# A change to a kernel

A Trainium2 kernel in raw Bass. Each change is traced through the code before it is run; then its result is given, and at the end why.

## The inputs

From the reference program:

~~~python
D_MODEL = 1024
BATCH = 1
SEQ = 1024
DEPTH = 1
DEC_BATCH = 1
DEC_SEQ = 32
PAST_LEN = 128
CHUNK = 64
HEAD_DIM = 64
D_CONV = D_MODEL // 2
CONV_W = 3
SWA_HEADS = 8
SWA_KV = 2
WINDOW = 128
DSA_HEADS = 8
DSA_KV = 2
TOPK_MAX = 256
IDX_HEADS = 4
IDX_DIM = 64
QBLK = 128
D_FF = 2816
FFN_CONV_W = 3
EPS = 1e-6
NEG = -1e30
SCALE = HEAD_DIM ** -0.5
IDX_SCALE = IDX_DIM ** -0.5
SPLIT_SIZES = [D_CONV, D_CONV, D_CONV,
               SWA_HEADS * HEAD_DIM, SWA_KV * HEAD_DIM, SWA_KV * HEAD_DIM,
               DSA_HEADS * HEAD_DIM, DSA_KV * HEAD_DIM, DSA_KV * HEAD_DIM,
               IDX_HEADS * IDX_DIM, IDX_DIM, IDX_HEADS,
               D_MODEL, D_MODEL, D_MODEL]
SPLIT_POINTS = [int(v) for v in np.cumsum(SPLIT_SIZES)[:-1]]
P_IN = int(sum(SPLIT_SIZES))
kernel_name = 'hybrid_streaming_encoder_step'
_drawn_inputs = setup_inputs
def setup_inputs(seed: int = 0) -> dict:
    key = jax.random.key(seed)
    ks = jax.random.split(key, 24)
    def nrm(k, shape, scale):
        return jax.random.normal(k, shape, jnp.float32) * scale
    swa_cache = min(WINDOW, PAST_LEN)
    return {
        'x_prompt': nrm(ks[0], (BATCH, SEQ, D_MODEL), 1.0),
        'x_sample': nrm(ks[1], (DEC_BATCH, DEC_SEQ, D_MODEL), 1.0),
        'state_conv_a': nrm(ks[2], (DEPTH, DEC_BATCH, CONV_W - 1, D_CONV), 0.5),
        'cache_swa_k': nrm(ks[3], (DEPTH, DEC_BATCH, swa_cache, SWA_KV, HEAD_DIM), 1.0),
        'cache_swa_v': nrm(ks[4], (DEPTH, DEC_BATCH, swa_cache, SWA_KV, HEAD_DIM), 1.0),
        'cache_dsa_k': nrm(ks[5], (DEPTH, DEC_BATCH, PAST_LEN, DSA_KV, HEAD_DIM), 1.0),
        'cache_dsa_v': nrm(ks[6], (DEPTH, DEC_BATCH, PAST_LEN, DSA_KV, HEAD_DIM), 1.0),
        'cache_idx_k': nrm(ks[7], (DEPTH, DEC_BATCH, PAST_LEN, IDX_DIM), 1.0),
        'state_ffn_conv': nrm(ks[8], (DEPTH, DEC_BATCH, FFN_CONV_W - 1, D_FF), 1.0),
        'norm_mix': 1.0 + nrm(ks[9], (DEPTH, D_MODEL), 0.1),
        'w_in': nrm(ks[10], (DEPTH, D_MODEL, P_IN), D_MODEL ** -0.5),
        'conv_a': nrm(ks[11], (DEPTH, CONV_W, D_CONV), 0.5),
        'w_a_out': nrm(ks[12], (DEPTH, D_CONV, D_MODEL), D_CONV ** -0.5),
        'attn_sinks': nrm(ks[13], (DEPTH, SWA_HEADS), 0.5),
        'w_swa_o': nrm(ks[14], (DEPTH, SWA_HEADS * HEAD_DIM, D_MODEL), (SWA_HEADS * HEAD_DIM) ** -0.5),
        'w_dsa_o': nrm(ks[15], (DEPTH, DSA_HEADS * HEAD_DIM, D_MODEL), (DSA_HEADS * HEAD_DIM) ** -0.5),
        'w_out': nrm(ks[16], (DEPTH, D_MODEL, D_MODEL), D_MODEL ** -0.5),
        'norm_ffn': 1.0 + nrm(ks[17], (DEPTH, D_MODEL), 0.1),
        'w_gate': nrm(ks[18], (DEPTH, D_MODEL, D_FF), D_MODEL ** -0.5),
        'w_up': nrm(ks[19], (DEPTH, D_MODEL, D_FF), D_MODEL ** -0.5),
        'conv_ffn': nrm(ks[20], (DEPTH, FFN_CONV_W, D_FF), 0.5),
        'w_down': nrm(ks[21], (DEPTH, D_FF, D_MODEL), D_FF ** -0.5),
        'norm_final': 1.0 + nrm(ks[22], (D_MODEL,), 0.1),
    }
def setup_inputs(seed=0):
    import zlib
    import numpy as np
    out = dict(_drawn_inputs(seed))
    spreads = {}
    factors = {'attn_sinks': 45.146}
    for name, (base, spread) in spreads.items():
        noise = np.random.default_rng([zlib.crc32(name.encode()), seed]).standard_normal(out[name].shape)
        drawn = base * np.exp(spread * noise) if base else spread * noise
        out[name] = __import__('jax').numpy.asarray(drawn.astype(out[name].dtype))
    for name, factor in factors.items():
        out[name] = (out[name] * factor).astype(out[name].dtype)
    return out
~~~

## The kernel

This version passes the check below. Parts that the changes do not touch are left out, as marked.

~~~python
from contextlib import ExitStack, contextmanager
import concourse.bass as bass
from concourse import mybir
ALU = mybir.AluOpType
ACT = mybir.ActivationFunctionType
F32 = mybir.dt.float32
F32R = mybir.dt.float32r
BF16 = mybir.dt.bfloat16
P = 128
D = 1024
KT = D // P
SEQ, DEC = 1024, 32
TOK = SEQ + DEC
BANK = 512
NB = 3
PIECE = TOK // NB
# ... lines 17 to 19 left out
HD = 64
NH, NKV = 8, 2
NJ = NH // NKV
# ... lines 23 to 40 left out
J_GA = J_A + 3 * CT
J_B = J_GA + KT + 2
J_WG = J_B + NJ + 2
J_GB = J_WG + KT - 2
J_C = J_GB + 2 * KT
# ... lines 46 to 59 left out
DOWN_ORDER = (Q_A11, Q_S1, Q_S2, Q_S4, Q_S3, Q_A12, Q_A22)
# ... lines 61 to 98 left out
    out, at, spent, due = {}, 0, 0.0, 0.0
    for place, weight in zip(places, weights):
        tiles, splits, ended = 0, [], None
        due += weight * scale
        last = place == places[-1]
# ... lines 104 to 121 left out
UNITS = KT // 2
# ... lines 123 to 127 left out
def pieces_of(y):
    first = 0 if y == 0 else units_before(y) // UNITS
# ... lines 130 to 133 left out
def evicted(n):
    return n // 2 + n % 2
def apart(eng):
    eng.nop(nofuse=True)
class Steps:
# ... lines 139 to 144 left out
    def wait(self, mark=None):
        back = 0 if mark is None else self.marked - mark
# ... lines 147 to 154 left out
def build(nc, ins, outs):
    with ExitStack() as ctx:
# ... lines 157 to 160 left out
        def place(name, shape, dt, units, extra=0):
            return nc.alloc_sbuf_tensor_at(name, shape, dt, offset=base + int(units * UNIT) + extra)
# ... lines 163 to 173 left out
        XR = place("x_rows_again", [P, NT + 1, D], F32, 24)
        A_HI = place("a_hi", [P, CT, TOK], F32R, 24)
        A_LO = place("a_lo", [P, CT, TOK], F32R, 28)
        QI = place("idx_q_parts", [P, IDXH, TOK], F32R, 16)
        KI = place("idx_k", [P, TOK], F32, 20)
# ... lines 179 to 188 stand in the diff
        G_LO = place("h2_lo", [P, KT, TOK], F32R, 24)
        MASK = place("key_mask", [P, SEL_COLS], F32, 34)
        MASK16 = place("key_mask_16", [P, SEL_COLS], BF16, 34)
        MASK_T = place("key_mask_copy", [P, D], BF16, 38, 14336)
        GATE0 = place("gates_round0", [P, KT, ROUNDS[0][1]], F32, 34, 2 * PACKED)
# ... lines 194 to 199 left out
        D_RAW = {d: place(f"mix{d}", [P, KH, HALF], F32, low) for d, (_, low) in D_AT.items()}
        D_HI = {d: place(f"mix{d}_hi", [P, KH, HALF], F32R, high) for d, (high, _) in D_AT.items()}
        D_LO = {d: place(f"mix{d}_lo", [P, KH, HALF], F32R, low) for d, (_, low) in D_AT.items()}
# ... lines 203 to 247 left out
        QS = place("sample_q", [P, P], F32, 38, 32768 + 640)
# ... lines 249 to 256 left out
        def quarter(name, dt, at, cols=KH * P):
# ... lines 258 to 285 left out
        def keep(name, cols, rows=P):
# ... lines 287 to 311 left out
        PS = ctx.enter_context(nc.psum_tensor("ps", [P, 8, BANK], F32))
# ... lines 313 to 317 left out
        k_lo = sem("k_lo_own")
        taken = [sem("taken0"), sem("taken1")]
# ... lines 320 to 328 left out
        staged = sem("staged")
# ... lines 330 to 332 left out
        q_hi = sem("q_hi")
        s_done, masked, negated, exp_done = sem("s_done"), sem("masked"), sem("negated"), sem("exp_done")
# ... lines 335 to 391 left out
        def group(k, rows=P):
            return PS[0:rows, NB * k:NB * k + NB, 0:PIECE]
        def tokens(ap):
            return ap.rearrange("p (b n) -> p b n", b=NB)
# ... lines 396 to 443 left out
        Y_ORDER = list(Y_BY)
        assert sorted(Y_ORDER) == sorted((*LATE_ROWS, *EARLY_ROWS)) and set(Y_ORDER[:len(LATE_ROWS)]) == set(LATE_ROWS)
        def y_banks(i):
            first = (0, 2, 6)[Y_ORDER.index(i) % 3]
# ... lines 448 to 450 left out
        def turned(i):
            first = 6 * (i % 2)
# ... lines 453 to 458 left out
        def pairs(kind, first):
            x, q, o = first
            out = []
            window = kind == "window"
            for i in (NT, *range(NT)) if window else (NT, *TILES):
                sample = i == NT
                for g in range(1 if sample else NKV):
                    for half in range(1 if sample else 2):
# ... lines 467 to 484 left out
                        out.append(dict(x=x, i=i, g=g, half=half, sample=sample, window=window, n=n,
                                        first=first_block, chunks=chunks, q=q, mask=mask, sinks=sinks, negative=negative, ub=x % 3,
# ... lines 487 to 491 left out
        WINDOW, _next = pairs("window", (0, 0, 0))
        SPARSE, _next = pairs("sparse", _next)
        for kind in (WINDOW, SPARSE):
            for r, pair in enumerate(kind):
                if pair["window"]:
# ... lines 497 to 503 left out
        def front(ps, y):
            found = [p for z, p in enumerate(ps) if z - p["ahead"] == y]
            return found[0] if found else None
        def probs_of(pair, h):
            a = pair["at"] + h * (pair["n"] + (2 if pair["window"] else 0))
# ... lines 509 to 512 left out
        def scores_of(pair, h):
            if pair["window"]:
                return PS[:, 2 * h, 0:pair["n"]]
            return PS[:, 2 * h:2 * h + 2, :].rearrange("p b n -> p (b n)")[:, 0:pair["n"]]
        def sums_bank(pair, g):
            return 6 + g if pair["window"] else 3 if pair["sample"] and g == 1 else 7
        def value_parts(a, b, high):
            parts = V_PARTS[:, a:b, :].rearrange("p t (q d) -> p t q d", d=HD)
            return parts[:, :, 0:4:3, :] if high else parts[:, :, 1:3, :]
        def attn_rows(buf, pair, g):
            n = DEC if pair["sample"] else P
            return buf[HD * g:HD * (g + 1), :, pair["i"] * P:pair["i"] * P + n]
        def attn_bank(pair, g, rows_of_group):
            r, n = HD * rows_of_group, DEC if pair["sample"] else P
# ... lines 527 to 532 stand in the diff
        R_IDX_C, R_IDX_W, R_IDX_K = 0, 1, 2
        R_B_C, R_B_V = 5, 7
        R_C_C, R_C_V = 10, 14
        TRIPLES = [(0, 4), (4, 8), (8, 9)]
        K_LAST = [(NT - 1, NT + 1)]
# ... lines 538 to 540 left out
        def idx_steps(m):
            return [(c, t) for c, (job, t) in enumerate(SLOTS) if job == m]
# ... lines 543 to 545 left out
        def _(sp):
# ... lines 547 to 571 left out
            def plain(k, src, tiles=KT, to=RAW):
                half = tiles // 2
# ... lines 574 to 583 left out
            def gate_loads(n0, gate, split):
                free_slot(n0, 0, 0)
                load(0, plain(0, columns(w_in, C_G + gate * D), to=WIN))
                sp.wait_ge(s_done, 2 * len(WINDOW))
# ... lines 588 to 634 left out
            sp.wait_ge(s_done, 2 * (len(WINDOW) + len(SPARSE)))
# ... lines 636 to 648 left out
            sp.dma_start(XR[0:DEC, NT, :], x_rows(NT)).then_inc(xr_in[NT // 2], 16)
# ... lines 650 to 657 left out
            def load_quarters(f, half):
                if f == 1:
                    sp.wait_ge(lo_ready, J_FFN + half)
                else:
                    sp.wait_ge(sums_ready, sums_before(f))
                    sp.wait_ge(q_lo_ready, products_before(f - 1) + Q_A12 + 1 if half == 0 else products_before(f))
                for dst, src in plain(half, columns(w_u if half else w_g, f * P)):
                    sp.dma_start(dst, src).then_inc(quarter_in[half], 16)
            def store_tile(f):
                if f == 0:
                    sp.wait_ge(taken[1], evicted(J_FFN + 1))
# ... lines 669 to 677 left out
            def load_halved(g, t):
# ... lines 679 to 686 left out
                for a, half in enumerate(to):
                    sp.dma_start(half, F_OUT[f, :, a * HALF:(a + 1) * HALF]).then_inc(f_in[t], 16)
            def load_pair(m):
# ... lines 690 to 693 left out
                for half in range(2):
                    if p == 0:
                        sp.wait_ge(lo_ready, J_DOWN[g - 1] + KT - 2 + half)
# ... lines 697 to 764 left out
        def _(pool):
# ... lines 766 to 776 left out
            def half(rows):
                return ss[0:rows, 3, 0:1]
            def split(n0, i, k, raw=RAW, tiles=KT):
                pool.wait_ge(hi_ready, n0 + 2 * i + k)
                nc.gpsimd.tensor_tensor(WLO[:, k, 0:tiles, :], raw[:, k, 0:tiles, :], WHI[:, k, 0:tiles, :].bitcast(F32),
                                        ALU.subtract).then_inc(lo_ready, 1)
# ... lines 783 to 788 left out
            def split_half(q, part):
# ... lines 790 to 794 left out
                nc.gpsimd.tensor_tensor(WLO[:, k, tiles, :], WIN[:, k, tiles, :], WHI[:, k, tiles, :].bitcast(F32),
                                        ALU.subtract).then_inc(lo_half if part == 0 else lo_ready, 1)
# ... lines 797 to 870 left out
            def add(j):
# ... lines 872 to 917 left out
            def weight_sums(f, part):
                n = sums_before(f)
                if part == 0:
                    for half in range(2):
                        pool.wait_ge(quarter_in[half], 32 * f)
                    pool.wait_ge(sums_ready, n)
                    pool.wait_ge(q_lo_ready, products_before(f - 1) + Q_S1 + 1)
                    nc.gpsimd.tensor_tensor(S1[:, :], A21, A22, ALU.add).then_inc(sums_ready, 1)
                    pool.wait_ge(sums_ready, n + 1)
                    nc.gpsimd.tensor_tensor(S2[:, :], S1[:, :], A11, ALU.subtract).then_inc(sums_ready, 1)
# ... lines 928 to 930 left out
                nc.gpsimd.tensor_tensor(S4[:, :], A12, S2[:, :], ALU.subtract).then_inc(sums_ready, 1)
                pool.wait_ge(product_done, products_before(f - 1) + Q_S3 + 1)
                nc.gpsimd.tensor_tensor(S3[:, :], A21, A11, ALU.subtract).then_inc(sums_ready, 1)
# ... lines 934 to 936 left out
            def pair_sums(m):
# ... lines 938 to 945 left out
                nc.gpsimd.tensor_tensor(DSUM[Q_S1][:, :], a21, a22, ALU.add).then_inc(pair_sum, 1)
# ... lines 947 to 949 left out
                nc.gpsimd.tensor_tensor(DSUM[Q_S2][:, :], DSUM[Q_S1][:, :], a11, ALU.subtract).then_inc(pair_sum, 1)
# ... lines 951 to 953 left out
                nc.gpsimd.tensor_tensor(DSUM[Q_S4][:, :], a12, DSUM[Q_S2][:, :], ALU.subtract).then_inc(pair_sum, 1)
# ... lines 955 to 958 left out
                nc.gpsimd.tensor_tensor(DSUM[Q_S3][:, :], a21, a11, ALU.subtract).then_inc(pair_sum, 1)
# ... lines 960 to 965 left out
            for f in range(1, FT):
# ... lines 967 to 977 left out
                nc.gpsimd.tensor_tensor(sample, sample, T3[:, SEQ:TOK], ALU.mult).then_inc(conv_ready, 1)
# ... lines 979 to 997 left out
        def _(pe):
# ... lines 999 to 1058 left out
            def idx_weights():
                pe.wait_ge(taken[1], 2)
                pe.wait_ge(staged, 1)
# ... lines 1062 to 1071 left out
            def idx_score(c):
                i, h = SCORED[c // IDXH], c % IDXH
                n = (i + 1) * P if i < NT else PAST + DEC
                if c == 0:
                    pe.wait_ge(rows_out, R_IDX_W + 1)
                    pe.wait_ge(staged, 3)
# ... lines 1078 to 1110 left out
            def late_gates():
                for q in range(len(LATE_GATES) * NB):
# ... lines 1113 to 1117 left out
                    for t in range(KT):
# ... lines 1119 to 1122 left out
                        if t == KT - 1:
                            last.then_inc(job_done if p == NB - 1 else piece_done, 1)
                        if t % 2 == 1:
                            yield
            def sparse_gates():
                for n in range(J_SG, J_BC):
# ... lines 1129 to 1134 left out
                    if n > J_SG:
                        pe.wait_ge(taken[(n - 1) % 2], evicted(n - 1))
# ... lines 1137 to 1161 left out
            def attention_jobs(n0, side, r_c, k_tiles):
                def cached():
                    pe.wait_ge(side_in[side], 32)
# ... lines 1165 to 1171 left out
                keys = [group_of(r_c + 1 + m, K_T, a, b) for m, (a, b) in enumerate(k_tiles)]
                r_v = r_c + 1 + len(keys)
                project(n0, 1, 0, H_HI, H_LO, between={1: cached, **{3 + 2 * m: g for m, g in enumerate(keys)}})
                pe.wait_ge(taken[1], n0 // 2 + 1)
                project(n0, 1, 1, H_HI, H_LO)
                values = [group_of(r_v + m, V_T, a, b) for m, (a, b) in enumerate(TRIPLES)]
                project(n0, 2, 0, H_HI, H_LO, between=dict(zip((0, 1, 5), values)))
                project(n0, 2, 1, H_HI, H_LO)
                pe.wait_ge(taken[0], n0 // 2 + 2)
                if side == 1:
                    fill(EARLY_UNITS[0])
# ... lines 1183 to 1189 stand in the diff
                    pe.wait_ge(masked, 2 * x)
                if pair["sample"]:
                    pe.wait_ge(staged, 5 if pair["window"] else 7)
                    for h in range(2):
                        rows = slice(HD * h, HD * (h + 1))
                        nc.tensor.matmul(scores_of(pair, h), QS[rows, :], KS[rows, :],
                                         start=True, stop=True).then_inc(s_done, 1)
# ... lines 1197 to 1208 stand in the diff
            def pt(pair, c):
                q = pair["q"] + c
                for h in range(2):
                    pe.wait_ge(probs[h], pair["x"] + 1)
                if q >= 2:
                    pe.wait_ge(pt_hi, q - 1)
                    pe.wait_ge(pt_lo, q - 1)
                for at, b in enumerate(pair["chunks"][c]):
                    rows = DEC if pair["sample"] and b == 1 else P
# ... lines 1218 to 1221 left out
            def pv(pair, c):
# ... lines 1223 to 1225 left out
                if c == 0 and pair["half"] == 0:
                    before = pair["o"] - (1 if pair["sample"] or (pair["i"], g) == (0, 0) or not pair["window"] else 2)
# ... lines 1228 to 1230 left out
                for at, b in enumerate(pair["chunks"][c]):
                    if pair["sample"]:
                        v, rows = (VC[:, :], P) if b == 0 else (VS[0:DEC, :], DEC)
# ... lines 1234 to 1237 left out
                    key = pair["first"] + b
                    end = b == pair["chunks"][-1][-1]
                    for p in (PT_HI, PT_LO):
                        last = nc.tensor.matmul(PS[:, sums_bank(pair, g),
                                                   2 * P * pair["half"]:2 * P * (pair["half"] + 1)],
                                                V_PARTS[:, key, g * P:(g + 1) * P],
                                                p[:, q % 2, 2 * P * at:2 * P * (at + 1)],
                                                start=b == 0 and p is PT_HI, stop=end and p is PT_LO)
                last.then_inc(pv_done, 1)
# ... lines 1247 to 1252 stand in the diff
                    if y + 2 < len(ps):
                        qk(ps[y + 2])
                    pt(pair, 0)
                    fill(units)
# ... lines 1257 to 1261 left out
                last = ps[-1]
                pv(last, len(last["chunks"]) - 1)
                pe.wait_ge(masked, 2 * (last["x"] + 1))
            def attend_sparse(ps):
# ... lines 1266 to 1271 stand in the diff
                        qk(ps[y + 2])
                    for c in range(len(pair["chunks"])):
                        pt(pair, c)
                        fill_sparse(y, c)
# ... lines 1276 to 1285 left out
            attention_jobs(J_B, 1, R_B_C, K_LAST)
            attend_window(WINDOW)
            pe.wait_ge(gate_out, 1 + len(LATE_GATES) * NB)
            gates(J_GB, O_HI, O_LO, o_lo, NT + 1)
            attention_jobs(J_C, 2, R_C_C, TRIPLES)
# ... lines 1291 to 1340 left out
            for f in range(1, FT):
# ... lines 1342 to 1344 left out
                elif f == 2:
                    pe.wait_ge(taken[0], evicted(J_FFN))
                    pe.wait_ge(taken[1], evicted(J_FFN + 1))
# ... lines 1348 to 1350 left out
                else:
                    pe.wait_ge(taken[0], evicted(J_FFN))
# ... lines 1353 to 1357 left out
                else:
                    pe.wait_ge(taken[1], evicted(J_FFN + 1))
# ... lines 1360 to 1368 left out
            def down_jobs(g):
                nf = DOWN_GROUPS[g]
                for j in range(KT):
# ... lines 1372 to 1377 left out
                    pe.wait_ge(taken[k], evicted(n - 2))
# ... lines 1379 to 1410 left out
            def down_pairs(s):
                for m in range(PAIRS * s, PAIRS * (s + 1)):
                    p, g = m % PAIRS, HALVED[s]
                    if p < 2:
                        pe.wait_ge(taken[p], evicted(J_DOWN[g - 1] + KT - 2 + p))
# ... lines 1416 to 1418 left out
                    if p == 0:
                        pe.wait_ge(taken[1], evicted(J_DOWN[g - 1] + KT - 1))
# ... lines 1421 to 1447 left out
            def y_rows(i):
                n, r = Y_ORDER.index(i), rows_of(i)
                first = (0, 2, 6)[n % 3]
# ... lines 1451 to 1465 left out
            row_sums(SQ_LAST, EARLY_ROWS, 5, first=False).then_inc(y_sums, 1)
# ... lines 1467 to 1472 left out
        def _(act):
            def copy(out, in_):
                return nc.scalar.activation(out, in_, ACT.Copy)
# ... lines 1476 to 1480 left out
            def split_half(q, part):
# ... lines 1482 to 1485 left out
                else:
                    act.wait_ge(raw_full[k], 32 * evicted(n))
# ... lines 1488 to 1518 left out
            for n in range(1, J_A):
# ... lines 1520 to 1528 left out
                else:
# ... lines 1530 to 1532 left out
                    copy(tokens(KI_HI[0:HD, :]), group(k, HD)).then_inc(idx_hi, 1)
# ... lines 1534 to 1558 left out
            def a_high(t):
                act.wait_ge(a_sum, t + 1)
                apart(act)
                copy(tile_at(A_HI, t), tokens(T1[:, 0:TOK])).then_inc(a_hi, 1)
            for m in range(3 * CT):
# ... lines 1564 to 1569 left out
                if m % 3 == 0:
                    act.wait_ge(a_lo, t + 1)
                    copy(tokens(T0[:, 0:TOK]), group(k)).then_inc(taken[k], 1)
                elif m % 3 == 1:
                    copy(tokens(T1[:, 0:TOK]), group(k)).then_inc(taken[k], 1)
# ... lines 1575 to 1577 left out
            nc.scalar.activation(tokens(T0[:, 0:TOK]), group(0), ACT.Tanh, scale=0.5).then_inc(taken[0], 1)
            for n in range(J_GA + 1, J_B):
                following(0, n // 2, n % 2, tiles=tiles_of(n + 1))
                if J_GA + 1 < n < J_B - 1:
                    done(0, n // 2, n % 2)
                    copy(tile_at(MACC, n - J_GA - 1), group(n % 2)).then_inc(taken[n % 2], 1)
            done(J_B - 2, 0, 1)
            act.wait_ge(taken[1], evicted(J_GA + 1))
            nc.scalar.activation(tokens(T0[:, 0:TOK]), group(1), ACT.Tanh, scale=0.5).then_inc(gate_out, 1)
            def late_gate(q):
                w, p = q // NB, q % NB
                if p < NB - 1:
                    act.wait_ge(piece_done, (NB - 1) * w + p + 1)
# ... lines 1591 to 1594 left out
                if p == 0 and w >= 2:
                    act.wait_ge(taken[w % 2], evicted(J_WG + w - 2))
# ... lines 1597 to 1599 left out
            def sparse_gates(y, c):
# ... lines 1601 to 1603 left out
                if ended is None:
# ... lines 1605 to 1614 left out
            def gates(n0):
                with act.Fori(0, KT) as j:
# ... lines 1617 to 1619 left out
                    nc.scalar.activation(tokens(T0[:, 0:TOK]), group(0), ACT.Tanh, scale=0.5).then_inc(taken[0], 1)
                    following(n0, j, 1)
            def attention_jobs(n0, side, r_c, k_tiles):
                following(n0, 0, 0)
                done(n0, 0, 0)
                if n0 == J_B:
                    act.wait_ge(stored[0], 32)
                copy(tokens(K_T[:, :]), group(0)).then_inc(taken[0], 1)
                own = [slice(HD * g, HD * (g + 1)) for g in range(NKV)]
                act.wait_ge(taken[0], n0 // 2)
                act.wait_ge(lo_ready, n0)
# ... lines 1631 to 1637 stand in the diff
                done(n0, 0, 1)
                copy(tokens(V_T[:, :]), group(1)).then_inc(taken[1], 1)
                for m in range(NJ):
                    i, k = 1 + m // 2, m % 2
                    following(n0, i, k, WIN)
                    if m == 0:
                        act.wait_ge(rows_t, r_c + 1)
                        copy(KS[:, 0:PAST], PS[:, 6 + r_c % 2, 0:PAST]).then_inc(rows_out, 1)
                        rows_from(K_ROWS, k_tiles, r_c + 1, side)
                    if m == 2:
# ... lines 1648 to 1654 stand in the diff
                    bank = 6 + (r + m) % 2
                    if b - a == 2:
                        copy(dst[:, a, :], PS[:, bank, 0:P])
                        copy(dst[0:DEC, a + 1, :], PS[0:DEC, bank, P:2 * P]).then_inc(rows_out, 1)
                        continue
                    n = rows_of(a)
                    src = PS[0:n, bank, 0:(b - a) * P].rearrange("p (t d) -> p t d", d=P)
                    if dst is V_ROWS and n == P:
                        copy(value_parts(a, b, True), src.rearrange("p t (g d) -> p t g d", g=NKV)).then_inc(v_hi, 1)
                        act.wait_ge(v_lo, 2 * (side - 1) + m + 1)
                    elif dst is V_ROWS:
                        copy(VS[0:n, :], src[:, 0, :])
                    copy(dst[0:n, a:b, :], src).then_inc(rows_out, 1)
            def exp(pair, h):
                x, ub = pair["x"], pair["ub"]
                act.wait_ge(negated, 2 * x + (2 if pair["window"] else h + 1))
                if h == 0 and pair["window"]:
                    act.wait_ge(sink_in, x + 1)
                p = with_sink(pair, h) if pair["window"] else probs_of(pair, h)
# ... lines 1674 to 1679 left out
            def pt_high(pair, c):
# ... lines 1681 to 1684 left out
                if pair["sample"]:
                    rows = DEC if c == 1 else P
# ... lines 1687 to 1762 left out
            def merged_high(m):
                act.wait_ge(sum_ready, m + 1)
                apart(act)
                nc.scalar.mul(tile_at(M_HI, SPARSE_ORDER[m]), tokens(merge_at(m)), 0.5).then_inc(m_hi, 1)
# ... lines 1767 to 1774 left out
            act.wait_ge(taken[(J_WO - 1) % 2], evicted(J_WO - 1))
# ... lines 1776 to 1781 left out
            def residual(i, k):
# ... lines 1783 to 1789 left out
                nc.scalar.activation(tokens(T1[:, 0:TOK]), tile_at(X2, j), ACT.Square).then_inc(res_sq, 1)
# ... lines 1791 to 1828 left out
            def silu(f):
# ... lines 1830 to 1833 left out
                nc.scalar.activation(T0[:, SEQ:TOK], T1[:, SEQ + 2:TOK + 2], ACT.Silu).then_inc(silu_done, 1)
# ... lines 1835 to 1980 left out
        def _(dve):
            step = Steps(dve, vector_step)
            V_ = nc.vector
            def split(n0, i, k):
                dve.wait_ge(hi_ready, n0 + 2 * i + k)
                V_.tensor_tensor(WLO[:, k, :, :], RAW[:, k, :, :], WHI[:, k, :, :].bitcast(F32),
                                 ALU.subtract).then_inc(lo_ready, 1)
# ... lines 1988 to 2012 left out
            def h_low(i):
# ... lines 2014 to 2016 left out
                V_.tensor_tensor(H_LO[:, :, i * P:i * P + r], src,
                                 H_HI[:, :, i * P:i * P + r].bitcast(F32), ALU.subtract).then_inc(h_lo, 1)
            done_low = 0
            def x_variance(m):
                a, b = X_BATCHES[m]
                dve.wait_ge(x_sq, b)
                V_.tensor_scalar(ss[:, 1, a:b], ss[:, 0, a:b], 1.0 / D, EPS,
                                 ALU.mult, ALU.add).then_inc(x_var, 1)
# ... lines 2025 to 2050 left out
            for n in range(1, J_A):
# ... lines 2052 to 2059 left out
                for p0 in (0, HD):
                    rows, other = slice(p0, p0 + HD), slice(HD - p0, 2 * HD - p0)
# ... lines 2062 to 2068 left out
            V_.tensor_copy(WS[:, :].rearrange("p (r t) -> p r t", t=DEC),
                           WIT[:, SEQ:TOK].unsqueeze(1).broadcast_to([IDXH, 4, DEC])).then_inc(staged, 1)
            dve.wait_ge(rows_out, R_IDX_C + 1)
            V_.tensor_copy(KSI[0:HD, PAST:PAST + DEC], KI[0:HD, SEQ:TOK])
            V_.tensor_copy(KSI[HD:P, PAST:PAST + DEC], KI[0:HD, SEQ:TOK]).then_inc(staged, 2)
            def score(i):
                return MASK[:, SEL_AT[i]:SEL_AT[i] + (i + 1) * P] if i < NT else MASK_S[:, :]
            def idx_sums(m):
                if m == 0:
                    dve.wait_ge(rows_out, R_IDX_W + 1)
                for c, _ in idx_steps(m):
# ... lines 2080 to 2088 left out
                    V_.scalar_tensor_tensor(s, S_SB[:, c % 2, 0:n], w, s, ALU.mult, ALU.add).then_inc(idx_sum, 1)
# ... lines 2090 to 2124 left out
            def conv_input(k, other):
# ... lines 2126 to 2131 left out
                V_.tensor_tensor(U[:, SEQ + 4:TOK + 4], PS[:, NB * k + 2, SEQ - full:PIECE],
                                 other[:, SEQ:TOK], ALU.mult).then_inc(taken[k], 1)
# ... lines 2134 to 2152 left out
            for m in range(3 * CT):
# ... lines 2154 to 2170 left out
                V_.tensor_tensor(tile_at(A_LO, t), tokens(T1[:, 0:TOK]),
                                 tile_at(A_HI, t).bitcast(F32), ALU.subtract).then_inc(a_lo, 1)
            def gates(n0, before=(), later=()):
                with dve.Fori(0, KT) as j:
                    with step.loop(j, KT, 2 * sum(rounds for _, rounds in (*before, *later))):
# ... lines 2176 to 2181 left out
                        dve.wait_ge(merged, j + len(LATE_GATES) * (NB - 1))
                        V_.scalar_tensor_tensor(tokens(T1[:, 0:TOK]), tokens(T0[:, 0:TOK]), 1.0, group(1), ALU.add,
                                                ALU.mult).then_inc(taken[1], 1)
            def sparse_merge():
                def low(m):
                    dve.wait_ge(m_hi, m + 1)
                    j = SPARSE_ORDER[m]
                    V_.scalar_tensor_tensor(tile_at(M_LO, j), tokens(merge_at(m)), 0.5,
                                            tile_at(M_HI, j).bitcast(F32), ALU.mult, ALU.subtract).then_inc(m_lo, 1)
                for m, j in enumerate(SPARSE_ORDER):
                    n = J_BC + m
                    done(0, n // 2, n % 2)
                    if m == 0:
                        for k in range(2):
                            dve.wait_ge(taken[k], evicted(J_BC - 2 + k))
                    else:
                        dve.wait_ge(sum_ready, m)
                    for r, (a, b) in enumerate(ROUNDS):
                        gate, fit = sparse_gate(r, j)
                        last = V_.scalar_tensor_tensor(fit(T1[:, a:b]), gate, 1.0,
                                                       fit(PS[:, NB * (n % 2) + r, 0:b - a]), ALU.add, ALU.mult)
                    last.then_inc(taken[n % 2], 1)
                    dve.wait_ge(taken[n % 2], evicted(n))
                    if m >= 2:
                        dve.wait_ge(m_lo, m - 1)
                    V_.tensor_tensor(tokens(merge_at(m)), tile_at(MACC, j), tokens(T1[:, 0:TOK]),
                                     ALU.add).then_inc(sum_ready, 1)
                    if m > 0:
# ... lines 2210 to 2227 stand in the diff
                        dve.wait_ge(rows_out, (R_B_C if side == 1 else R_C_C) + 1)
                        V_.tensor_copy(KS[:, PAST:PAST + DEC], K_T[:, SEQ:TOK]).then_inc(staged, 1)
                    if m == 4:
                        for y, (a, b) in enumerate(TRIPLES[:2]):
                            dve.wait_ge(v_hi, 2 * (side - 1) + y + 1)
                            src = PS[:, 6 + (r_v + y) % 2, 0:(b - a) * P].rearrange("p (t d) -> p t d", d=P)
                            V_.tensor_tensor(value_parts(a, b, False), src.rearrange("p t (g d) -> p t g d", g=NKV),
                                             value_parts(a, b, True).bitcast(F32), ALU.subtract).then_inc(v_lo, 1)
                    if m < len(work):
                        select(*work[m])
# ... lines 2238 to 2245 stand in the diff
                        own = [slice(HD * g, HD * (g + 1)) for g in range(NKV)]
                        for g in range(NKV):
                            V_.tensor_tensor(K_LO[g][own[g], :], K_T[own[g], 0:SEQ], K_HI[g][own[g], :].bitcast(F32),
                                             ALU.subtract).then_inc(k_lo, 1)
                        for g in range(NKV):
# ... lines 2251 to 2258 stand in the diff
                if h == 0 and pair["free"]:
                    dve.wait_ge(pt_done, pair["free"])
                if h == 0 and not window and not pair["sample"] and pair["x"] == SPARSE[1]["x"]:
                    dve.wait_ge(stored[2], 16 * 4)
                top, neg = stat[:, ub, 0, h:h + 1], stat[:, ub, 1, h:h + 1]
                out = probs_of(pair, h)
                if pair["mask"] is None:
                    V_.tensor_scalar(out, scores_of(pair, h), SCALE, None, ALU.mult, ALU.max,
                                     accum_out=top).then_inc(masked, 1)
                else:
                    V_.tensor_tensor_reduce(out=out, in0=scores_of(pair, h), in1=pair["mask"], scale=SCALE,
                                            scalar=-3.4e38, op0=ALU.add, op1=ALU.max,
                                            accum_out=top).then_inc(masked, 1)
                if not window:
# ... lines 2273 to 2298 left out
            def pt_low(pair, c):
# ... lines 2300 to 2304 left out
                else:
                    n = 2 * P * len(pair["chunks"][c])
                    dve.wait_ge(pt_hi, q + 1)
                    V_.tensor_tensor(PT_LO[:, q % 2, 0:n], PS[:, 4 + q % 2, 0:n],
                                     PT_HI[:, q % 2, 0:n].bitcast(F32), ALU.subtract).then_inc(pt_lo, 1)
# ... lines 2310 to 2319 left out
            def attend(ps):
                window = ps[0]["window"]
# ... lines 2322 to 2362 left out
            for j in range(KT):
                n = J_GA + 1 + j
                done(0, n // 2, n % 2)
                if j == 0:
                    dve.wait_ge(taken[0], evicted(J_GA))
# ... lines 2368 to 2393 left out
            def residual(i, k):
                    j = 2 * i + k
                    done(J_WO, i, k)
                    V_.tensor_tensor(tile_at(X2, j), group(k), tile_at(X2, j), ALU.add).then_inc(taken[k], 1)
                    dve.wait_ge(taken[k], J_WO // 2 + i + k)
                    dve.wait_ge(g_hi, j + 1)
                    V_.scalar_tensor_tensor(tile_at(G_LO, j), tile_at(X2, j), vec_at(j, V_NORM),
                                            tile_at(G_HI, j).bitcast(F32), ALU.mult,
                                            ALU.subtract).then_inc(g_lo, 1)
                    dve.wait_ge(res_sq, j + 1)
                    dve.wait_ge(ssq_sum, j + 1)
                    V_.tensor_tensor(T0[:, 0:TOK], T0[:, 0:TOK], T1[:, 0:TOK], ALU.add).then_inc(ssq_sum, 1)
# ... lines 2406 to 2411 left out
            def mix_raw(j, d):
# ... lines 2413 to 2420 left out
                V_.scalar_tensor_tensor(D_RAW[d][:, j, :], X2[:, t, a:a + HALF], vec_at(t, V_NORM),
                                        D_RAW[b][:, j, :], ALU.mult, ALU.subtract).then_inc(d_raw[d], 1)
            def mix_low(j, d):
# ... lines 2424 to 2428 left out
                V_.tensor_tensor(D_LO[d][:, j, :], D_RAW[d][:, j, :], D_HI[d][:, j, :].bitcast(F32),
                                 ALU.subtract).then_inc(d_ready[d], 1)
            def first_sum(n):
                to, x, y, op = ((S1, A21, A22, ALU.add), (S2, S1[:, :], A11, ALU.subtract),
                                (S4, A12, S2[:, :], ALU.subtract), (S3, A21, A11, ALU.subtract))[n]
                if n == 0:
                    for half in range(2):
                        dve.wait_ge(quarter_in[half], 32)
                dve.wait_ge(sums_ready, n)
                V_.tensor_tensor(to[:, :], x, y, op).then_inc(sums_ready, 1)
            def quarter_low(f, *which):
                for q in which:
# ... lines 2441 to 2443 left out
                    V_.tensor_tensor(WQ_LO[q][:, :], src, WQ_HI[q][:, :].bitcast(F32),
                                     ALU.subtract).then_inc(q_lo_ready, 1)
            def gate_first(f):
# ... lines 2447 to 2449 left out
                V_.tensor_tensor(halves(U[:, 2:2 + HALF]), bank_pair(Y_PAIR), halves(X1[:, :]),
                                 ALU.add).then_inc(first_gate, 1)
            def up_last(f):
                dve.wait_ge(product_done, products_before(f) + Q_S3 + 1)
                dve.wait_ge(snapped, 3 * (f - 1) + 3)
                V_.tensor_tensor(halves(Z1[:, :]), bank_pair(x_pair(f)), halves(Z1[:, :]), ALU.add).then_inc(last_up, 1)
            def gate_last(f):
# ... lines 2457 to 2462 left out
                V_.tensor_tensor(U[:, SEQ + 4:TOK + 4], z[:, 1, prompt:QP], X2B[:, QP + prompt:HALF],
                                 ALU.add).then_inc(last_gate, 1)
# ... lines 2465 to 2477 left out
            def tile_low(g, t):
                dve.wait_ge(f_hi, jobs_before(g) + t + 1)
                V_.tensor_tensor(F_LO[t][:, :], F_RAW[t][:, :], F_HI[t][:, :].bitcast(F32),
                                 ALU.subtract).then_inc(f_lo, 1)
            def down_low(n, tiles):
                k = n % 2
                dve.wait_ge(hi_ready, n)
                V_.tensor_tensor(WLO[:, k, 0:tiles, :], RAW[:, k, 0:tiles, :], WHI[:, k, 0:tiles, :].bitcast(F32),
                                 ALU.subtract).then_inc(lo_ready, 1)
            def mixed_raw(s, j):
# ... lines 2488 to 2496 left out
                V_.tensor_tensor(e1, e3, b11, ALU.subtract).then_inc(d_raw[1], 1)
                dve.wait_ge(d_raw[1], n)
                V_.tensor_tensor(e2, b22, e1, ALU.subtract).then_inc(d_raw[2], 1)
                V_.tensor_tensor(e3, e3, b22, ALU.subtract).then_inc(d_raw[3], 1)
                dve.wait_ge(d_raw[2], n)
                V_.tensor_tensor(e4, b21, e2, ALU.subtract).then_inc(d_raw[4], 1)
            def halved_low(s, j):
                dve.wait_ge(d_raw[1], mixed_count(s, j))
                dve.wait_ge(b_hi, whole_count(s, j, 0))
                V_.tensor_tensor(E_LO[0][j][:, :], E_RAW[0][j][:, :], E_HI[0][j][:, :].bitcast(F32),
                                 ALU.subtract).then_inc(b_ready, 1)
# ... lines 2508 to 2510 left out
                V_.tensor_tensor(B2_LO[:, j, :], B2_RAW[:, j, :], B2_HI[:, j, :].bitcast(F32),
                                 ALU.subtract).then_inc(b_ready, 1)
            def mixed_low(s, j):
                n = mixed_count(s, j)
                for d in (1, 2, 3, 4):
                    dve.wait_ge(d_raw[{1: 2, 2: 4}.get(d, d)], n)
                    dve.wait_ge(d_hi[d], n)
                    V_.tensor_tensor(E_LO[d][j][:, :], E_RAW[d][j][:, :], E_HI[d][j][:, :].bitcast(F32),
                                     ALU.subtract).then_inc(d_ready[d], 1)
# ... lines 2520 to 2524 left out
            def add(m, q):
# ... lines 2526 to 2551 left out
            def following_lows(m, i):
                p = m % PAIRS
                if p == 0:
                    own = {0: DOWN_ORDER[4:5], 1: DOWN_ORDER[5:]}.get(i, ())
# ... lines 2556 to 2743 left out
~~~

## The check

Each version is built for the chip and then run in the instruction-level simulator with its race detector on. The run must end, and the outputs must be finite and agree with the reference within bounds. A version can fail by a data race, a semaphore race, a deadlock, NaN or inf, wrong values, a read of memory that it has not written, or a refusal by the build. The simulator fills memory that was never written with NaN and refuses most reads of bytes that still belong to an earlier tile.

## Change 1, to the kernel above

~~~diff
--- before.py
+++ after.py
@@ -179,10 +179,11 @@
         KI_HI = place("idx_k_hi", [P, TOK], F32R, 21)
         KI_LO = place("idx_k_lo", [P, TOK], F32R, 22)
         WIT = place("idx_w", [IDXH, TOK], F32, 23)
-        Q_HI = place("q_hi", [P, NJ, TOK], F32R, 24)
+        Q_EVEN = place("q_parts_even", [P, NJ, TOK], F32R, 24)
         K_LO0 = place("k_lo0", [P, SEQ], F32R, 29)
         K_HI0 = place("k_hi0", [P, SEQ], F32R, 28)
-        Q_LO = place("q_lo", [P, NJ, TOK], F32R, 30)
+        Q_ODD = place("q_parts_odd", [P, NJ, TOK], F32R, 30)
+        Q_PARTS = (Q_EVEN, Q_ODD)
         O_HI = place("attn_hi", [P, NJ, TOK], F32R, 24)
         O_LO = place("attn_lo", [P, NJ, TOK], F32R, 30)
         O_SUM = place("attn_sum", [P, NJ, TOK], F32, 30)
@@ -527,6 +528,8 @@
             return PS[r:r + HD, sums_bank(pair, g), 0:NJ * n].rearrange("p (j t) -> p j t", j=NJ)
         def parts_before(pair):
             return pair["o"] if pair["window"] else pair["o"] - 1
+        def head_bank(k, h):
+            return PS[HD * h:HD * (h + 1), NB * k:NB * k + NB, 0:PIECE]
         def groups_of(pair):
             return range(NKV) if pair["sample"] else [pair["g"]]
         X_BATCHES = [(0, 2), (2, 4), (4, 6), (6, NT + 1)]
@@ -1183,7 +1186,6 @@
                 pe.wait_ge(rows_out, r_v + 3)
                 if side == 2:
                     fill_sparse(-1, 0)
-                pe.wait_ge(taken[1], n0 // 2 + 3)
             def qk(pair):
                 x, n = pair["x"], pair["n"]
                 if x >= 1:
@@ -1197,12 +1199,22 @@
                     return
                 m, at, k0 = 2 * pair["g"] + pair["half"], pair["i"] * P, pair["first"] * P
                 k_hi, k_lo = K_HI[pair["g"]], K_LO[pair["g"]]
+                if pair["i"] == 0:
+                    pe.wait_ge(taken[m % 2], evicted((J_B if pair["window"] else J_C) + 2 + m))
+                if n <= BANK:
+                    for h in range(2):
+                        for k in (k_hi, k_lo):
+                            last = nc.tensor.matmul(scores_of(pair, h), Q_PARTS[h][:, m, at:at + P], k[:, k0:k0 + n],
+                                                    start=k is k_hi, stop=k is k_lo)
+                        last.then_inc(s_done, 1)
+                    return
                 for a in range(0, n, BANK):
                     b = min(a + BANK, n)
-                    for turn, (q, k) in enumerate(((Q_HI, k_hi), (Q_HI, k_lo), (Q_LO, k_hi))):
-                        for h in range(2):
-                            rows = slice(HD * h, HD * (h + 1))
-                            last = nc.tensor.matmul(scores_of(pair, h)[:, a:b], q[rows, m, at:at + P],
+                    for turn, (low, k) in enumerate(((True, k_hi), (False, k_hi), (False, k_lo))):
+                        for h in (1, 0) if low else (0, 1):
+                            half = 1 - h if low else h
+                            rows = slice(HD * half, HD * (half + 1))
+                            last = nc.tensor.matmul(scores_of(pair, h)[:, a:b], Q_PARTS[h][rows, m, at:at + P],
                                                     k[rows, k0 + a:k0 + b], start=turn == 0, stop=turn == 2)
                             if b == n and turn == 2:
                                 last.then_inc(s_done, 1)
@@ -1247,6 +1259,7 @@
             def attend_window(ps):
                 for pair in ps[0:2]:
                     qk(pair)
+                pe.wait_ge(taken[1], evicted(J_B + NJ + 1))
                 fill(EARLY_UNITS[1])
                 for y, pair in enumerate(ps):
                     units = units_before(y + 1) - units_before(y)
@@ -1266,6 +1279,7 @@
                 for pair in ps[0:2]:
                     qk(pair)
                 fill_sparse(-1, 1)
+                pe.wait_ge(taken[1], evicted(J_C + NJ + 1))
                 for y, pair in enumerate(ps):
                     late = y + 2 < len(ps) and ps[y + 2]["ahead"] == 1
                     if y + 2 < len(ps) and not late:
@@ -1631,7 +1645,7 @@
                 for g in range(NKV):
                     last = copy(K_HI[g][own[g], :], K_T[own[g], 0:SEQ])
                 last.then_inc(q_hi, 1)
-                act.wait_ge(q_hi, (NJ + 1) * (side - 1) + 1)
+                act.wait_ge(q_hi, (2 * NJ + 1) * (side - 1) + 1)
                 for g in range(NKV):
                     copy(K_HI[g][own[1 - g], :], K_HI[g][own[g], :].bitcast(F32))
                 following(n0, 0, 1, WIN)
@@ -1648,7 +1662,8 @@
                         act.wait_ge(staged, 4 if side == 1 else 6)
                         rows_from(V_ROWS, TRIPLES, r_c + 1 + len(k_tiles), side)
                     done(n0, i, k)
-                    copy(tokens(Q_HI[:, m, :]), group(k)).then_inc(q_hi, 1)
+                    for h in range(2):
+                        copy(tokens(Q_PARTS[h][HD * h:HD * (h + 1), m, :]), head_bank(k, h)).then_inc(q_hi, 1)
             def rows_from(dst, tiles, r, side):
                 for m, (a, b) in enumerate(tiles):
                     act.wait_ge(rows_t, r + m + 1)
@@ -2210,18 +2225,19 @@
                         low(m - 1)
                 low(KT - 1)
             def attention_jobs(n0, side, r_v, *work):
-                heads = (NJ + 1) * (side - 1)
-                def sample_queries(g):
-                    for k in range(2):
-                        dve.wait_ge(taken[k], evicted(n0 + 2 + 2 * g + k))
+                heads = (2 * NJ + 1) * (side - 1)
+                def low(m, k):
                     for h in range(2):
-                        out = QS[HD * g:HD * (g + 1), :].rearrange("p (j t) -> p j t", t=DEC)[:, h:NJ:2, :]
-                        high, lows = (q[HD * h:HD * (h + 1), 2 * g:2 * g + 2, SEQ:TOK].bitcast(F32) for q in (Q_HI, Q_LO))
-                        last = V_.tensor_tensor(out, high, lows, ALU.add)
-                    return last
-                def low(n, out, high):
-                    dve.wait_ge(q_hi, heads + n + 1)
-                    V_.tensor_tensor(out, group(k), high.bitcast(F32), ALU.subtract).then_inc(taken[k], 1)
+                        own, other = slice(HD * h, HD * (h + 1)), slice(HD * (1 - h), HD * (2 - h))
+                        j, at = NJ // 2 * (m % 2) + h, SEQ - 2 * PIECE
+                        dve.wait_ge(q_hi, heads + 1 + 2 * m + h + 1)
+                        first = V_.tensor_copy(QS[HD * (m // 2):HD * (m // 2 + 1), j * DEC:(j + 1) * DEC],
+                                               PS[own, NB * k + 2, at:at + DEC])
+                        if (m, h) == (NJ - 1, 1):
+                            first.then_inc(staged, 1)
+                        last = V_.tensor_tensor(tokens(Q_PARTS[h][other, m, :]), head_bank(k, h),
+                                                tokens(Q_PARTS[h][own, m, :]).bitcast(F32), ALU.subtract)
+                    last.then_inc(taken[k], 1)
                 for m in range(NJ + 2):
                     k = m % 2
                     if m == 2:
@@ -2238,8 +2254,6 @@
                     if m == NJ + 1 and side == 2:
                         to_mask(SEL[1])
                         to_mask(SEL[2])
-                    if m == NJ + 1:
-                        sample_queries(0)
                     if m == 0:
                         dve.wait_ge(q_hi, heads + 1)
                         dve.wait_ge(lo_ready, n0 + 1)
@@ -2251,8 +2265,7 @@
                             dve.wait_ge(k_lo, NKV * (side - 1) + g + 1)
                             V_.tensor_copy(K_LO[g][own[1 - g], :], K_LO[g][own[g], :].bitcast(F32))
                     elif m > 1:
-                        low(m - 1, tokens(Q_LO[:, m - 2, :]), tokens(Q_HI[:, m - 2, :]))
-                sample_queries(1).then_inc(staged, 1)
+                        low(m - 2, k)
             def mask_max(pair, h):
                 x, ub, n, window = pair["x"], pair["ub"], pair["n"], pair["window"]
                 dve.wait_ge(s_done, 2 * x + h + 1)
~~~

### Trace

**Step 1. The hunks in order.**
- Placement: `Q_HI`/`Q_LO` (offsets 24 and 30) become `Q_EVEN`/`Q_ODD`, same shape and places, tupled as `Q_PARTS`.
- New helper `head_bank(k, h)`: 64 partitions of the three banks of group k.
- PE `attention_jobs`: the closing `taken[1]` wait goes.
- PE `qk`: a `taken` wait for `i == 0`; a 128-row path for `n <= BANK`; new row order above it.
- `attend_window`, `attend_sparse`: `taken[1]` wait after the first two `qk`.
- ACT: `q_hi` base becomes `2*NJ+1`; two half copies per job.
- DVE: `sample_queries` goes; `low(m, k)` writes `QS` and both low halves; one `staged` increment moves.

**Step 2. Layout.** With h=0, `own` is 0:64 and `other` is 64:128, so `Q_EVEN` holds head 0 high on 0:64 and low on 64:128. With h=1, `own` is 64:128 and `other` is slice(0, 64), so `Q_ODD` holds high on 64:128 and low on 0:64. `K_HI[g]` gets both halves by `copy(K_HI[g][own[1 - g], :], ...)`, and `K_LO[g]` by the `tensor_copy` on DVE. A 128-row product with `k_hi` gives hi·hi + lo·hi, and with `k_lo` hi·lo + lo·lo. That is the old sum plus a tiny term. `start=k is k_hi` and `stop=k is k_lo` open and close one group per head bank.

**Step 3. The long path.** Turn 0 takes h=1 with half=0, then h=0 with half=1: the low halves. Turns 1 and 2 take rows of h, high, with `k_hi` then `k_lo`. Start falls once per bank, and `s_done` rises twice per pair, in head order. The values are right.

**Step 4. `q_hi` counts.** Side 1: key copy makes 1; four jobs of two make 9 = 2·4+1. ACT waits 1, then for side 2 waits 10. DVE waits `heads + 1 + 2*m + h + 1`: m=0 gives 2 and 3, m=3 gives 8 and 9; side 2 gives 11 to 18. ACT is the only printed incrementer. These counts agree.

**Step 5. `taken`.** `low` increments `taken[k]` once per job, on its last instruction, as before. `evicted(n0+5)` with n0 even is n0//2+3, the removed value. `evicted(J+2+m)` for m=0..3 gives n0//2+1, +1... checked: n0+2 gives n0//2+1, n0+3 gives n0//2+2, n0+4 gives n0//2+2, n0+5 gives n0//2+3. Each belongs to job m's own release on bank group m%2.

**Step 6. Does the sample `qk` run too early without the removed wait?** It writes banks 0 and 2. Group 0 is banks 0 to 2, last used by m=2. It waits `staged` 5 or 7, raised at (m,h) = (3,1), behind m=2's `low` on the strict-FIFO DVE queue. All `QS` writes precede or are that instruction. The m=3 work still reading then is in banks 3 to 5, which the sample does not touch: n=160 stays in the first bank of each head. Closed by `pe.wait_ge(staged, 5 if pair["window"] else 7)`.

**Step 7. Does the second `qk` run too early, notably a sparse tile using bank 3 or a tile other than 0?** `if x >= 1: pe.wait_ge(masked, 2 * x)` makes it wait for the first pair's maxima. DVE produces these after the whole of `attention_jobs`, including `low(3)`. So the m=3 read of banks 3 to 5 and all `Q_PARTS` writes are finished, whichever `TILES` order holds. There is no cycle: `low` needs no score, and the first pair's mask needs only the first `s_done`.

**Step 8. `staged` counts.** Side 1 enters at 3, the `KS` copy makes 4, (3,1) makes 5; side 2 makes 6 and 7. ACT's waits of 4 and 6 still match. One increment was removed and one added.

**Step 9. `QS` contents.** `j = 2*(m%2)+h`, rows `HD*(m//2)`. The old form placed head h of tile 2g+j' at column h+2j', the same place. `at` = 1024−704 = 320, ending at 352, exactly the piece's end. The raw PSUM value replaces high+low. In side 2, `QS` is written from m=0, earlier than before. The window sample's reads ended before its `s_done`, which DVE waited on. `QS`'s neighbours at offset 38 are partly left out.

**Step 10. ACT and DVE in the same PSUM banks.** After the first `q_hi` of a job, DVE reads partitions 0:64 while ACT may read 64:128 of the same banks. The Trainium skill's PSUM page keeps collisions to one bank and one 32-partition quadrant, and different quadrants ran clean. For h=1 DVE waits for ACT's second copy. The next job of that group is held by `taken[k]`. No shared quadrant is ever read by both at once.

**Step 11. Operands.** `tensor_tensor` has one PSUM input and one SBUF input, with 64 partitions starting at 0 or 64; the output may start at the other half. ACT writes F32R in SBUF, as before.

**Step 12. ACT now writes part of `Q_ODD` at offset 30, where `Q_LO` was DVE's alone.** In side 2 these bytes are `O_LO`/`O_SUM`, read by PE in `gates(J_GB)`. ACT copies only after `done(n0, i, k)`, and PE matmuls complete in program order. In side 1, `A_LO` (28 to 32) was read by PE earlier, under the same order. Whether a DVE scratch of `select` lies at 32 to 34 is in lines left out.

**Step 13. Outputs over queries.** `attn_rows` of group 0 cover all four job slots of tile i on partitions 0:64, in both buffers. Group 1's last `qk` on the tile is issued at y+2, ahead of the `pv` that finishes group 0. The new `qk` reads the same tile columns at the same point in PE order, so the overwrite still follows.

**Step 14. Row tiles into one bank.** On the long path the low product of h=0 uses rows 64:128 into bank 0, and the next matmul uses rows 0:64 into bank 0. The Trainium skill's PSUM page says different row tiles may not write one bank at the same time, and no wait stands between these two. The old code kept each head on one row tile. In the new order, rows 0, 64, 0, 64, the third matmul can begin when the first leaves its rows, near the end of the second. This is a real hazard on the chip for sparse tiles with n above 512. Whether the check follows overlap inside the PE queue is not shown; matmuls there start and complete in program order.

**Step 15. Weighing.** Counts, layout, values and the moved waits all hold. The riskiest new access is the adjacent row tiles in one bank, where only PE program order stands; next is ACT's write to `Q_ODD`, closed by `done(n0, i, k)` for the printed users. The forecast is a pass, with a PSUM conflict or race as the main alternative.

Verdict before the run: it passes the check (chance of passing: 66 in 100).

### Result

The version failed with a data race.

~~~text
PsumBankConflict: PSUM bank conflict (core 0): PE WRITE(ps) and the earlier PE WRITE(ps) both use PSUM bank 0, partitions 0-31, and nothing orders them: the earlier instruction is PE instruction #4599 and engine PE is only synchronized with PE instructions through #4576. PSUM collision: two Tensor Engine matmuls from different row tiles (stationary operands at SBUF partitions 64 and 0, tiling mode 64x128) write the same PSUM bank quadrant (partitions 0-127 and 0-127) without ordering. The PE array runs different row tiles of one tiling mode concurrently; on trn2 this is NRT error 1004 (PSUM_COLLISION) at 4 or more fp32 columns per matmul and silently wrong sums at 1-2 columns.
Prior Instruction I-6704 :  PE Matmult out=[dt.float32@ps_set:[[4096, 128], [1, 512]]] in=[dt.float32r@k_hi0_70_set+65536:[[1024, 64], [1, 512]], dt.float32r@q_parts_even_68_set+270848:[[4224, 64], [1, 128]]] start_tensor_calc=True stop_tensor_calc=False tile_size=(64, 128) tile_position=(64, 0) 
Current Instruction I-6705 :  PE Matmult out=[dt.float32@ps_set:[[4096, 128], [1, 512]]] in=[dt.float32r@k_hi0_70_set:[[1024, 64], [1, 512]], dt.float32r@q_parts_even_68_set+512:[[4224, 64], [1, 128]]] start_tensor_calc=False stop_tensor_calc=False tile_size=(64, 128) tile_position=(0, 0) 
~~~

## Trying a fix

Step 14 found it: prior I-6704 is the low product, `Q_PARTS[0]` rows at tile_position (64, 0); current I-6705 is turn 1's high product at (0, 0). Both write 512 columns of bank 0, with PE synchronized only through #4576. Full 128-row products leave a single row tile.

~~~diff
--- before.py
+++ after.py
@@ -1202,21 +1202,11 @@
                 if pair["i"] == 0:
                     pe.wait_ge(taken[m % 2], evicted((J_B if pair["window"] else J_C) + 2 + m))
-                if n <= BANK:
-                    for h in range(2):
+                for h in range(2):
+                    for a in range(0, n, BANK):
+                        b = min(a + BANK, n)
                         for k in (k_hi, k_lo):
-                            last = nc.tensor.matmul(scores_of(pair, h), Q_PARTS[h][:, m, at:at + P], k[:, k0:k0 + n],
-                                                    start=k is k_hi, stop=k is k_lo)
-                        last.then_inc(s_done, 1)
-                    return
-                for a in range(0, n, BANK):
-                    b = min(a + BANK, n)
-                    for turn, (low, k) in enumerate(((True, k_hi), (False, k_hi), (False, k_lo))):
-                        for h in (1, 0) if low else (0, 1):
-                            half = 1 - h if low else h
-                            rows = slice(HD * half, HD * (half + 1))
-                            last = nc.tensor.matmul(scores_of(pair, h)[:, a:b], Q_PARTS[h][rows, m, at:at + P],
-                                                    k[rows, k0 + a:k0 + b], start=turn == 0, stop=turn == 2)
-                            if b == n and turn == 2:
-                                last.then_inc(s_done, 1)
+                            last = nc.tensor.matmul(scores_of(pair, h)[:, a:b], Q_PARTS[h][:, m, at:at + P],
+                                                    k[:, k0 + a:k0 + b], start=k is k_hi, stop=k is k_lo)
+                    last.then_inc(s_done, 1)
             def pt(pair, c):
                 q = pair["q"] + c
~~~

Every non-sample score product now spans 128 partitions, so these products no longer write a bank from two row tiles of one mode. Each bank still opens with `k_hi` and closes with `k_lo`, and `s_done` still rises once per head, in head order. The sum gains only lo·lo for long tiles. No count or placement moves. The remaining risk is a later fault hidden by the first, such as scratch overlapping `Q_ODD` or the sparse phase's bank 3; a pass is likelier. Chance of passing: 84 in 100.

The patched version passed the check.

The run bears the cause out, and the check found no second fault behind it; the patched version was not run on a chip. The patch cures the fault: all non-sample score products use 128 rows, so these products no longer write a bank from two row tiles. It gives up the split long path, where six 64-row products per span become four 128-row ones and the two heads can no longer overlap on separate row tiles.

## Why change 1 failed

The deciding rule comes from the check's message and the PSUM page that step 14 names: different row tiles of one tiling mode may not write one bank × quadrant at the same time, and program order does not prevent that. Before the change, each head kept its own 64 rows and its own banks in every turn. A chip would be harmed too: the page measured error 1004 at four or more fp32 columns per matmul.

The trace in hindsight. Step 14 found the exact pair and the page's rule, "no wait stands between these two", and called it "a real hazard". It then left the outcome open because "matmuls there start and complete in program order". Ordered starts and ends do not exclude overlap: the Trainium skill's TensorE page shows row tiles starting about 4 ns apart and running together. The ban covers two TensorE writes, which queue order does not lift. These facts were at hand before the run and spoke for a failure; that the check follows overlap inside the PE queue is shown only by the result.

Step 14's timing is plausible: the third matmul shares rows 0:64 with the first and so follows it, while the second, on rows 64:128, may still be writing bank 0. Even a short overlap there is the fault. Step 15 weighed sound counts, layout and waits against a hazard that none of them removes. The patched version passed with those counts, that layout and the moved waits unchanged, so only the row tiles needed mending for this check.

To carry over. When a change moves the contraction rows of matmuls that write one PSUM bank, list the row tile of each write to that bank × quadrant; two different row tiles of one tiling mode are a fault there unless something makes the earlier write finish before the later one starts, and queue order alone does not.
